# A change to a kernel

A Trainium2 kernel in raw Bass. Each change is traced through the code before it is run; then its result is given, and at the end why.

## The inputs

From the reference program:

~~~python
D_MODEL = 2048
BATCH = 1
SEQ = 512
DEPTH = 1
CHUNK = 64
D_MIX = D_MODEL
SB_HEADS = 8
SB_HEAD_DIM = 128
D_SB = SB_HEADS * SB_HEAD_DIM
POOL_WINDOWS = (2, 4, 8, 16)
POOL_GROUPS = len(POOL_WINDOWS)
D_POOL = D_MIX - D_SB
POOL_GROUP = D_POOL // POOL_GROUPS
D_IN = 4 * D_SB + 2 * D_POOL
Q_BLOCK = 128
EPS = 1e-6
kernel_name = "hybrid_stickbreak_pool_block"
_drawn_inputs = setup_inputs
def setup_inputs(seed: int = 0) -> dict:
    key = jax.random.key(seed)
    ks = jax.random.split(key, 8)
    x = jax.random.normal(ks[0], (BATCH, SEQ, D_MODEL), jnp.float32)
    pre_norm_gain = 1.0 + 0.05 * jax.random.normal(ks[1], (DEPTH, D_MODEL), jnp.float32)
    w_in = jax.random.normal(ks[2], (DEPTH, D_MODEL, D_IN), jnp.float32) * D_MODEL ** -0.5
    w_pool = jax.random.normal(ks[3], (DEPTH, POOL_GROUPS, POOL_GROUP, POOL_GROUP), jnp.float32) * POOL_GROUP ** -0.5
    pool_scale = 1.0 + 0.1 * jax.random.normal(ks[4], (DEPTH, D_POOL), jnp.float32)
    w_out = jax.random.normal(ks[5], (DEPTH, D_MIX, D_MODEL), jnp.float32) * D_MIX ** -0.5
    post_norm_gain = 1.0 + 0.05 * jax.random.normal(ks[6], (DEPTH, D_MODEL), jnp.float32)
    return {"x": x, "pre_norm_gain": pre_norm_gain, "w_in": w_in, "w_pool": w_pool,
            "pool_scale": pool_scale, "w_out": w_out, "post_norm_gain": post_norm_gain}
def setup_inputs(seed=0):
    import zlib
    import numpy as np
    out = dict(_drawn_inputs(seed))
    spreads = {}
    factors = {}
    for name, (base, spread) in spreads.items():
        noise = np.random.default_rng([zlib.crc32(name.encode()), seed]).standard_normal(out[name].shape)
        drawn = base * np.exp(spread * noise) if base else spread * noise
        out[name] = __import__('jax').numpy.asarray(drawn.astype(out[name].dtype))
    for name, factor in factors.items():
        out[name] = (out[name] * factor).astype(out[name].dtype)
    return out
~~~

## The kernel

This version passes the check below. Parts that the changes do not touch are left out, as marked.

~~~python
from contextlib import ExitStack
import concourse.bass as bass
from concourse import mybir
F32 = mybir.dt.float32
F32R = mybir.dt.float32r
ACT = mybir.ActivationFunctionType
ALU = mybir.AluOpType
AX_X = mybir.AxisListType.X
P = 128
BANK = 512
SEQ = 512
D = 2048
KT = D // P
HEADS = 8
HD = 128
D_SB = HEADS * HD
GROUPS = 4
WINDOWS = (2, 4, 8, 16)
MAX_WINDOW = WINDOWS[-1]
TT = SEQ // P
CHUNK = 2048
KC = CHUNK // BANK
KK = KT // KC
V_CHUNKS = (D_SB // BANK) * KK
PER_HEAD = 5
HEAD_CHUNKS = PER_HEAD * HEADS
OUT_CHUNKS = (D // BANK) * KK
SCALE = float(HD) ** -0.5
EPS = 1e-6
WIDTH = [SEQ - P * b for b in range(TT)]
START = [0, BANK, 2 * BANK, BANK + WIDTH[1]]
TRI_COLS = sum(WIDTH)
def hybrid_layer(nc, xT, x, pre_gain, w_v, w_heads, w_pool, pool_scale, w_out, post_gain, out):
    with ExitStack() as ctx:
        def sb(name, shape, dt=F32, scope=ctx):
            return scope.enter_context(nc.sbuf_tensor(name, shape, dt))
        def sem(name):
            return ctx.enter_context(nc.semaphore(name))
        act_hi = sb("act_hi", [P, KT * SEQ], F32R)
        act_lo = sb("act_lo", [P, KT * SEQ], F32R)
        w_hi = [sb(f"w_hi{i}", [P, CHUNK], F32R) for i in range(2)]
        w_lo = [sb(f"w_lo{i}", [P, CHUNK], F32R) for i in range(2)]
        w_raw = [sb(f"w_raw{i}", [P, CHUNK]) for i in range(2)]
        mix = sb("mix", [P, KT * SEQ])
# ... lines 45 to 51 left out
        pool_scale_col = sb("pool_scale_col", [P, 2 * GROUPS])
# ... lines 53 to 84 left out
        ps = ctx.enter_context(nc.psum_tensor("ps", [P, 8 * BANK], F32))
        def bank(i):
            return ps[:, i * BANK:(i + 1) * BANK]
        ROWS = 0
        scores = ps[:, 0:TRI_COLS]
        Y = 3
        ACC = 4
        POOL = 6
        ms_ps = ps[:, POOL * BANK:POOL * BANK + TT]
        rstd_ps = bank(POOL + 1)
        small_loaded = sem("small_loaded")
        rows_gain_loaded = sem("rows_gain_loaded")
        X_PIECES = [(0, 2), (2, 4), (4, 8), (8, 12), (12, 16)]
        x_loaded = [sem(f"x_loaded{i}") for i in range(len(X_PIECES))]
        raw_loaded = [sem(f"raw_loaded{i}") for i in range(2)]
        wp_loaded = sem("wp_loaded")
        out_stored = sem("out_stored")
        w_hi_done = sem("w_hi_done")
        w_split = sem("w_split")
        chunk_done = sem("chunk_done")
        x_hi_done = sem("x_hi_done")
        x_split = sem("x_split")
# ... lines 107 to 137 left out
        y_done = sem("y_done")
        y_free = sem("y_free")
# ... lines 140 to 145 left out
        gate_done = sem("gate_done")
# ... lines 147 to 154 left out
        pool_free = sem("pool_free")
        mix_hi_done = sem("mix_hi_done")
        mix_split = sem("mix_split")
        rows_done = sem("rows_done")
        rows_free = sem("rows_free")
        rows_squared = sem("rows_squared")
        out_summed = sem("out_summed")
        out_ms_ready = sem("out_ms_ready")
        out_rstd_ready = sem("out_rstd_ready")
        final_done = sem("final_done")
        POOL_CONSTS = 4
        H0 = V_CHUNKS
        O0 = V_CHUNKS + HEAD_CHUNKS
        N_CHUNKS = O0 + OUT_CHUNKS
        def act_tile(t, k):
            return t[:, k * SEQ:(k + 1) * SEQ]
        block = ctx.enter_context(nc.Block())
        @block.sync
        def _(sp):
            for n in range(V_CHUNKS):
                if n >= 2:
                    sp.wait_ge(w_split, n - 1)
                sp.dma_start(w_raw[n % 2][:, :], w_v[n]).then_inc(raw_loaded[n % 2], 16)
                if n == 0:
                    sp.dma_start(pool_scale_col[:, :], pool_scale).then_inc(small_loaded, 16)
                if n == 3:
                    sp.dma_start(post_gain_rows[:, :],
                                 post_gain.partition_broadcast(P)).then_inc(rows_gain_loaded, 16)
            with sp.Fori(0, HEADS // 2) as i:
                for j in range(2):
                    for m in range(PER_HEAD):
                        at = PER_HEAD * j + m
                        n = H0 + 2 * PER_HEAD * i + at
                        sp.wait_ge(w_split, n - 1)
                        sp.dma_start(w_raw[at % 2][:, :],
                                     w_heads[2 * PER_HEAD * i + at]).then_inc(raw_loaded[at % 2], 16)
                        if m == 1:
                            sp.wait_ge(wp_ready, 2 * i + j + 1)
                            sp.dma_start(wp_raw[:, :], w_pool[2 * i + j]).then_inc(wp_loaded, 16)
            with sp.Fori(0, OUT_CHUNKS // 4) as dc:
                for kk in range(4):
                    sp.wait_ge(w_split, O0 + 4 * dc + kk - 1)
                    sp.dma_start(w_raw[kk % 2][:, :], w_out[4 * dc + kk]).then_inc(raw_loaded[kk % 2], 16)
            for s in range(2):
                sp.wait_ge(w_split, N_CHUNKS - 1 + s)
                sp.dma_start(w_raw[s][:, :], x[s]).then_inc(raw_loaded[s], 16)
            for s in range(TT):
                for half in range(2):
                    sp.wait_ge(final_done, 2 * s + half + 1)
                    a = half * D // 2
                    sp.dma_start(out[s][:, a:a + D // 2],
                                 mix[:, s * D + a:s * D + a + D // 2]).then_inc(out_stored, 16)
                if s + 2 < TT:
                    sp.dma_start(w_raw[s % 2][:, :], x[s + 2]).then_inc(raw_loaded[s % 2], 16)
            sp.wait_ge(out_stored, 16 * 2 * TT)
        @block.scalar
        def _(act):
            act.dma_start(pre_gain_col[:, :], pre_gain).then_inc(small_loaded, 16)
            for i, (a, b) in enumerate(X_PIECES):
                act.dma_start(mix[:, a * SEQ:b * SEQ], xT[:, a * SEQ:b * SEQ]).then_inc(x_loaded[i], 16)
            act.preload_act_table_set("natural_log_exp_and_others")
            def w_hi_of(n, raw, slot, count):
                act.wait_ge(raw_loaded[raw], 16 * count)
                act.activation(w_hi[slot][:, :], w_raw[raw][:, :], ACT.Copy).then_inc(w_hi_done, 1)
            def x_hi_of(piece):
                act.wait_ge(x_loaded[piece], 16)
                for k in range(*X_PIECES[piece]):
                    act.activation(act_tile(act_hi, k), act_tile(mix, k), ACT.Copy,
                                   scale=pre_gain_col[:, k:k + 1]).then_inc(x_hi_done, 1)
            def square_of(k):
                if k >= 3:
                    act.wait_ge(ss_added, k - 2)
                dst = ss_part[:, :] if k == 0 else square[k % 2]
                act.activation(dst, act_tile(mix, k), ACT.Square).then_inc(squared, 1)
            act.wait_ge(small_loaded, 32)
            x_hi_of(0)
            w_hi_of(0, 0, 0, 1)
            x_hi_of(1)
            x_hi_of(2)
            w_hi_of(1, 1, 1, 1)
            x_hi_of(3)
            x_hi_of(4)
            for k in range(KT // 2):
                square_of(k)
            for n in range(V_CHUNKS):
                act.wait_ge(chunk_done, n + 1)
                w_hi_of(n + 2, n % 2, n % 2, (n + 2) // 2 + 1)
                if n == 0:
                    for k in range(KT // 2, KT):
                        square_of(k)
            def gate(h, which):
                n = 2 * h + which + 1
                act.wait_ge(gate_drained, n + 1)
                act.activation(work[:, :], drained[:, :], ACT.Abs).then_inc(gate_abs, 1)
                act.wait_ge(gate_abs, n)
                act.activation(work[:, :], work[:, :], ACT.Exp, scale=-1.0).then_inc(gate_exp, 1)
                act.wait_ge(gate_exp, n)
                act.activation(work[:, :], work[:, :], ACT.Ln, bias=1.0).then_inc(gate_ln, 1)
                act.wait_ge(gate_logsig, n)
                act.activation(work[:, :], work[:, :], ACT.Exp).then_inc(gate_sig, 1)
            with act.Fori(0, HEADS // 2) as i:
                for j in range(2):
                    h = 2 * i + j
                    for m in range(PER_HEAD):
                        at = PER_HEAD * j + m
                        n = H0 + 2 * PER_HEAD * i + at
                        act.wait_ge(chunk_done, n + 1)
                        w_hi_of(n + 2, at % 2, at % 2, PER_HEAD * i + (H0 + at + 2) // 2 + 1)
                        if m == 1:
                            act.wait_ge(scores_done, h + 1)
                            act.activation(tri[:, :], scores, ACT.Abs).then_inc(z_abs, 1)
                            act.wait_ge(z_abs, h + 1)
                            act.activation(tri[:, :], tri[:, :], ACT.Exp, scale=-1.0).then_inc(z_exp, 1)
                            act.wait_ge(z_exp, h + 1)
                            act.activation(tri[:, :], tri[:, :], ACT.Ln, bias=1.0).then_inc(z_ln, 1)
                        if m == 2:
                            act.wait_ge(softplus_masked, 2 * h + 2)
                            act.activation(tri_hi[:, :], tri[:, :], ACT.Copy).then_inc(softplus_hi, 1)
                            gate(h, 0)
                        if m == 3:
                            act.wait_ge(logits_done, h + 1)
                            act.activation(tri[:, :], scores, ACT.Exp).then_inc(weights_exp, 1)
                            act.wait_ge(weights_masked, 2 * h + 2)
                            act.activation(tri_hi[:, :], tri[:, :], ACT.Copy).then_inc(weights_hi, 1)
                        if m == 4:
                            gate(h, 1)
            act.wait_ge(gate_done, 1 + 2 * HEADS)
            for k in range(KT):
                if k == KT - 2:
                    act.wait_ge(pool_free, 1 + 2 * GROUPS)
                act.activation(act_tile(act_hi, k), act_tile(mix, k), ACT.Copy).then_inc(mix_hi_done, 1)
            def rows_square(s, dc):
                act.activation(bank(ACC + s), bank(ROWS + s), ACT.Square,
                               accum_out=out_ss[:, bass.ds(4 * s + dc, 1)]).then_inc(rows_squared, 1)
            with act.Fori(0, 3) as dc:
                for kk in range(KK):
                    n = O0 + KK * dc + kk
                    if kk == 3:
                        for s in range(TT - 1):
                            act.wait_ge(rows_done, 3 * (2 + dc) + s + 1)
                            rows_square(s, dc)
                    act.wait_ge(chunk_done, n + 1)
                    w_hi_of(n + 2, kk % 2, kk % 2, 2 * dc + (O0 + kk + 2) // 2 + 1)
                rows_square(TT - 1, dc)
            for i in (2, 3):
                n = N_CHUNKS - 4 + i
                w_hi_of(n, i % 2, i, n // 2 + 1)
            for s in range(TT):
                act.wait_ge(rows_done, 3 * 5 + s + 1)
                rows_square(s, 3)
        @block.vector
        def _(dve):
            for free in (u_drained, gate_drained, gate_done, y_free, pool_free, wp_ready):
# ... lines 308 to 313 left out
            VEC = 3 + GROUPS
            def w_lo_of(n, raw, slot):
                dve.wait_ge(w_hi_done, n + 1)
                dve.tensor_tensor(w_lo[slot][:, :], w_raw[raw][:, :], w_hi[slot][:, :].bitcast(F32),
                                  ALU.subtract).then_inc(w_split, 1)
            def x_lo_of(piece):
                for k in range(*X_PIECES[piece]):
                    dve.wait_ge(x_hi_done, k + 1)
                    dve.scalar_tensor_tensor(act_tile(act_lo, k), act_tile(mix, k),
                                             pre_gain_col[:, k:k + 1],
                                             act_tile(act_hi, k).bitcast(F32),
                                             ALU.mult, ALU.subtract).then_inc(x_split, 1)
            def add_square(k):
                dve.wait_ge(squared, k + 1)
                if k >= 2:
                    dve.wait_ge(ss_added, k - 1)
                dve.tensor_tensor(ss_part[:, :], ss_part[:, :], square[k % 2],
                                  ALU.add).then_inc(ss_added, 1)
            dve.wait_ge(small_loaded, 32)
            x_lo_of(0)
            w_lo_of(0, 0, 0)
            x_lo_of(1)
            x_lo_of(2)
            w_lo_of(1, 1, 1)
            x_lo_of(3)
            x_lo_of(4)
            for k in range(1, KT // 2):
                add_square(k)
            dve.wait_ge(pool_const, 1)
            dve.reciprocal(positions[:, :], positions[:, :]).then_inc(vec_const, 1)
            dve.wait_ge(vec_const, VEC + 1)
            for g, w in enumerate(WINDOWS):
                dve.tensor_scalar(count_fix[:, g * MAX_WINDOW:(g + 1) * MAX_WINDOW], positions[:, :],
                                  float(w), 1.0, ALU.mult, ALU.max).then_inc(vec_const, 1)
            def v_rows_of(g, s):
                if s < TT - 1:
                    dve.wait_ge(rows_done, 3 * g + s + 1)
                else:
                    dve.wait_ge(chunk_done, KK * (g + 1))
                ins = dve.tensor_scalar(v_rows[:, s * D_SB + g * BANK:s * D_SB + (g + 1) * BANK],
                                        bank(ROWS + s), rstd_col[:, s:s + 1], None, ALU.mult)
                ins.then_inc(rows_free, 1)
            for n in range(V_CHUNKS):
                w_lo_of(n + 2, n % 2, n % 2)
# ... lines 358 to 371 left out
                if n == 3:
                    dve.wait_ge(rstd_spread, 1)
                    dve.tensor_copy(rstd_rows[:, :], rstd_ps).then_inc(rstd_ready, 1)
                    dve.memset(cumsum[:, 0:MAX_WINDOW], 0.0).then_inc(vec_const, 1)
                if n == V_CHUNKS - 2:
                    for s in range(TT):
                        v_rows_of(1, s)
            dve.wait_ge(rstd_ready, 2)
            dve.wait_ge(rows_free, 2 * TT)
            dve.wait_ge(vec_const, VEC + 2 + GROUPS)
            def drain_qk(at, n, count, hi, lo, scale):
                dve.wait_ge(chunk_done, n + 1)
                if hi is q_hi:
                    dve.wait_ge(gate_done, count)
                else:
                    dve.wait_ge(qk_ready, count - 1)
# ... lines 388 to 392 left out
                dve.tensor_tensor(lo[:, :], drained[:, :], hi[:, :].bitcast(F32),
                                  ALU.subtract).then_inc(qk_ready, 1)
            def drain_gate(at, n):
                dve.wait_ge(chunk_done, n + 1)
                dve.tensor_tensor(drained[:, :], bank(ACC + at % 2), rstd_rows[:, :],
                                  ALU.mult).then_inc(gate_drained, 1)
            def gate(h, which, tile):
                n = 2 * h + which + 1
                dve.wait_ge(gate_ln, n)
                dve.scalar_tensor_tensor(work[:, :], drained[:, :], 0.0, work[:, :],
                                         ALU.min, ALU.subtract).then_inc(gate_logsig, 1)
                dve.wait_ge(gate_sig, n)
                dve.tensor_tensor(mix[:, bass.ds(tile * SEQ, SEQ)], drained[:, :], work[:, :],
                                  ALU.mult).then_inc(gate_done, 1)
            with dve.Fori(0, HEADS // 2) as i:
                lagged = dve.snap(dve.to_reg(MAX_WINDOW - (2 << i)), min_val=0, max_val=MAX_WINDOW - 2)
                for j in range(2):
                    h = 2 * i + j
                    at = PER_HEAD * j
                    n = H0 + 2 * PER_HEAD * i + at
                    drain_qk(at, n, 2 * h + 1, q_hi, q_lo, SCALE)
                    w_lo_of(n + 2, at % 2, at % 2)
# ... lines 415 to 424 left out
                    dve.tensor_tensor(tri_lo[:, :], tri[:, :], tri_hi[:, :].bitcast(F32),
                                      ALU.subtract).then_inc(softplus_ready, 1)
                    dve.wait_ge(v_hi_done, h + 1)
                    dve.tensor_tensor(q_lo[:, :].rearrange("p (b d) -> p b d", b=TT),
                                      v_rows[:, :].rearrange("p (b c) -> p b c", b=TT)
                                      [:, :, bass.ds(h * HD, HD)],
                                      q_hi[:, :].rearrange("p (b d) -> p b d", b=TT).bitcast(F32),
                                      ALU.subtract).then_inc(v_ready, 1)
                    dve.wait_ge(wp_hi_done, h + 1)
                    dve.tensor_tensor(k_lo[:, 0:2 * P], wp_raw[:, :], k_hi[:, 0:2 * P].bitcast(F32),
                                      ALU.subtract).then_inc(wp_ready, 1)
                    gate(h, 0, h)
                    at, n = at + 1, n + 1
                    dve.wait_ge(chunk_done, n + 1)
                    dve.wait_ge(gate_done, 2 * h + 2)
                    dve.tensor_tensor(drained[:, :], bank(ACC + at % 2), rstd_rows[:, :],
                                      ALU.mult).then_inc(u_drained, 1)
# ... lines 442 to 446 left out
                    dve.tensor_tensor(work[:, :], cumsum[:, MAX_WINDOW:],
                                      cumsum[:, bass.ds(lagged, SEQ)],
                                      ALU.subtract).then_inc(u_window, 1)
                    dve.wait_ge(u_window, h + 1)
                    dve.tensor_tensor(work[:, 0:MAX_WINDOW], work[:, 0:MAX_WINDOW],
# ... lines 452 to 454 left out
                    dve.scalar_tensor_tensor(work[:, :], work[:, :], inv_window[:, bass.ds(i, 1)],
                                             drained[:, :], ALU.mult, ALU.subtract).then_inc(u_mixed, 1)
                    dve.wait_ge(u_mixed, h + 1)
                    dve.tensor_copy(mixed_hi[:, :], work[:, :]).then_inc(mixed_hi_done, 1)
                    dve.wait_ge(mixed_hi_done, h + 1)
                    dve.tensor_tensor(mixed_lo[:, :], work[:, :], mixed_hi[:, :].bitcast(F32),
                                      ALU.subtract).then_inc(mixed_ready, 1)
                    dve.wait_ge(weights_hi, h + 1)
                    dve.tensor_tensor(tri_lo[:, :], tri[:, :], tri_hi[:, :].bitcast(F32),
                                      ALU.subtract).then_inc(weights_ready, 1)
                    at, n = at + 1, n + 1
                    dve.wait_ge(mixed_ready, h + 1)
                    drain_gate(at, n)
                    w_lo_of(n + 2, at % 2, at % 2)
                    dve.wait_ge(y_done, h + 1)
                    dve.tensor_tensor(mix[:, bass.ds(h * SEQ, SEQ)], bank(Y),
                                      mix[:, bass.ds(h * SEQ, SEQ)], ALU.mult).then_inc(y_free, 1)
                    gate(h, 1, HEADS + h)
                    if j == 1:
                        dve.wait_ge(pool_done, i + 1)
                        dve.wait_ge(gate_done, 2 * h + 3)
                        for t in range(2):
                            rows = mix[:, bass.ds((HEADS + 2 * i + t) * SEQ, SEQ)]
                            dve.scalar_tensor_tensor(rows, bank(POOL + t),
                                                     pool_scale_col[:, bass.ds(2 * i + t, 1)], rows,
                                                     ALU.mult, ALU.mult).then_inc(pool_free, 1)
            for k in range(KT):
                dve.wait_ge(mix_hi_done, k + 1)
                dve.tensor_tensor(act_tile(act_lo, k), act_tile(mix, k),
                                  act_tile(act_hi, k).bitcast(F32),
                                  ALU.subtract).then_inc(mix_split, 1)
            def rows_gain(s, dc):
                dve.tensor_tensor(mix[:, bass.ds(s * D + dc * BANK, BANK)], bank(ROWS + s),
                                  post_gain_rows[:, bass.ds(dc * BANK, BANK)],
                                  ALU.mult).then_inc(rows_free, 1)
            dve.wait_ge(rows_gain_loaded, 16)
            dve.wait_ge(mix_split, KT)
            with dve.Fori(0, 3) as dc:
                for kk in range(KK):
                    n = O0 + KK * dc + kk
                    if kk == 3:
                        for s in range(TT - 1):
                            dve.wait_ge(rows_squared, 4 * dc + s + 1)
                            rows_gain(s, dc)
                    w_lo_of(n + 2, kk % 2, kk % 2)
                dve.wait_ge(rows_squared, 4 * dc + TT)
                rows_gain(TT - 1, dc)
            for i in (2, 3):
                w_lo_of(N_CHUNKS - 4 + i, i % 2, i)
            for s in range(TT):
                dve.wait_ge(rows_squared, 12 + s + 1)
                rows_gain(s, 3)
                dve.tensor_reduce(out_ms[:, s:s + 1], out_ss[:, 4 * s:4 * s + 4], AX_X,
                                  ALU.add).then_inc(out_summed, 1)
                dve.wait_ge(out_summed, s + 1)
                dve.tensor_scalar(out_ms[:, s:s + 1], out_ms[:, s:s + 1], 1.0 / D, EPS,
                                  ALU.mult, ALU.add).then_inc(out_ms_ready, 1)
                dve.wait_ge(out_rstd_ready, s + 1)
                dve.wait_ge(raw_loaded[s % 2], 16 * (N_CHUNKS // 2 + s // 2 + 1))
                dve.wait_ge(rows_free, 2 * TT + 12 + s + 1)
                for half in range(2):
                    rows = mix[:, s * D + half * D // 2:s * D + (half + 1) * D // 2]
                    dve.scalar_tensor_tensor(rows, rows, out_rstd[:, s:s + 1],
                                             w_raw[s % 2][:, half * D // 2:(half + 1) * D // 2],
                                             ALU.mult, ALU.add).then_inc(final_done, 1)
        @block.gpsimd
        def _(pool):
            pool.iota(positions[:, :], [[1, MAX_WINDOW]], base=1, channel_multiplier=0,
                      allow_small_or_imprecise_dtypes=True).then_inc(pool_const, 1)
            pool.memset(eye, 0.0).then_inc(eye_ready, 1)
            pool.wait_ge(eye_ready, 1)
            pool.affine_select(out=eye, in_=eye, compare_op=ALU.not_equal, fill=1.0, base=0,
                               pattern=[[-1, P]], channel_multiplier=1).then_inc(eye_ready, 1)
            pool.memset(fill, -1.0).then_inc(pool_const, 1)
            pool.wait_ge(pool_const, 2)
            pool.tensor_copy(neg_ones[:, :], fill).then_inc(pool_const, 1)
            pool.affine_select(out=neg_tri[:, :], in_=fill, compare_op=ALU.is_ge, fill=0.0, base=0,
                               pattern=[[-1, P]], channel_multiplier=1).then_inc(pool_const, 1)
            pool.wait_ge(ms_ready, 1)
            pool.wait_ge(vec_const, 1)
            pool.tensor_tensor(rstd_col[:, :], ms_col[:, :], neg_half[:, 0:1].to_broadcast([P, TT]),
                               ALU.pow).then_inc(rstd_ready, 1)
            def mask(done):
                for first, step in ((START[0], START[1] - START[0]), (START[3], START[2] - START[3])):
                    sq = tri[:, first:first + 2 * step].rearrange("p (b c) -> p b c", b=2)[:, :, 0:P]
                    pool.affine_select(out=sq, in_=sq, compare_op=ALU.is_gt, fill=0.0, base=0,
                                       pattern=[[0, 2], [1, P]], channel_multiplier=-1).then_inc(done, 1)
            with pool.Fori(0, HEADS // 2) as i:
                for j in range(2):
                    h = 2 * i + j
                    pool.wait_ge(scores_done, h + 1)
                    pool.tensor_copy(q_hi[:, :].rearrange("p (b d) -> p b d", b=TT),
                                     v_rows[:, :].rearrange("p (b c) -> p b c", b=TT)
                                     [:, :, bass.ds(h * HD, HD)]).then_inc(v_hi_done, 1)
                    pool.wait_ge(wp_loaded, 16 * (h + 1)).then_inc(pool_woken, 1)
                    pool.tensor_copy(k_hi[:, 0:2 * P], wp_raw[:, :]).then_inc(wp_hi_done, 1)
                    pool.wait_ge(softplus_done, h + 1).then_inc(pool_woken, 1)
                    mask(softplus_masked)
                    pool.wait_ge(weights_exp, h + 1).then_inc(pool_woken, 1)
                    mask(weights_masked)
            for s in range(TT):
                pool.wait_ge(out_ms_ready, s + 1)
                pool.tensor_tensor(out_rstd[:, s:s + 1], out_ms[:, s:s + 1], neg_half[:, 0:1],
                                   ALU.pow).then_inc(out_rstd_ready, 1)
        @block.tensor
        def _(pe):
            def three(dst, sta, mov, first, last):
                pe.matmul(dst, sta[0], mov[0], start=first, stop=False, skip_group_check=True)
                pe.matmul(dst, sta[0], mov[1], start=False, stop=False, skip_group_check=True)
                return pe.matmul(dst, sta[1], mov[0], start=False, stop=last, skip_group_check=True)
            def both(pair, a, b):
                return pair[0][:, a:b], pair[1][:, a:b]
            acts = (act_hi, act_lo)
            ws = list(zip(w_hi, w_lo))
            def rows_tile(s, kk, slot):
                for k in range(KC):
                    a = (kk * KC + k) * SEQ + s * P
                    mm = three(bank(ROWS + s), both(acts, a, a + P),
                               both(ws[slot], k * BANK, (k + 1) * BANK),
                               kk == 0 and k == 0, kk == KK - 1 and k == KC - 1)
                return mm
            for g in range(2):
                for kk in range(KK):
                    n = KK * g + kk
                    pe.wait_ge(w_split, n + 1)
                    if g == 0:
                        pe.wait_ge(x_split, KC * (kk + 1))
                    for s in range(TT):
                        if kk == 0 and g == 1:
                            pe.wait_ge(rows_free, s + 1)
                        mm = rows_tile(s, kk, n % 2)
                        if kk == KK - 1 and s < TT - 1:
                            mm.then_inc(rows_done, 1)
                    mm.then_inc(chunk_done, 1)
                    if n == 2:
                        pe.wait_ge(ss_added, KT - 1)
                        pe.wait_ge(vec_const, 3)
                        for s in range(TT):
                            mm = pe.matmul(ms_ps[:, s:s + 1], ss_part[:, s * P:(s + 1) * P],
                                           ones_col[:, 0:1], start=True, stop=True)
                        mm.then_inc(ms_summed, 1)
                    if n == 3:
                        pe.wait_ge(diag_ready, TT)
                        pe.matmul(rstd_ps, ones_sq, rstd_diag, start=True,
                                  stop=True).then_inc(rstd_spread, 1)
            def column_tiles(at, k0, k1):
                for k in range(k0, k1):
                    mm = three(bank(ACC + at % 2), both(ws[at % 2], k * P, (k + 1) * P),
                               both(acts, k * SEQ, (k + 1) * SEQ), k == 0, k == KT - 1)
                return mm
            def tri_part(b, skip=0):
                return START[b] + skip * P, START[b] + WIDTH[b]
            def qk(h):
                pe.wait_ge(qk_ready, 2 * h + 2)
                for b in range(TT):
                    a, z = tri_part(b)
                    mm = three(ps[:, a:z], both((k_hi, k_lo), b * P, (b + 1) * P),
                               both((q_hi, q_lo), b * P, SEQ), b < 3, False)
                mm.then_inc(scores_done, 1)
            def suffix_sums(h):
                pe.wait_ge(softplus_ready, h + 1)
                for b in range(TT):
                    for later in range(b, TT):
                        a, z = tri_part(b, later - b)
                        src, end = tri_part(later)
                        sta = neg_tri if later == b else neg_ones
                        pe.matmul(ps[:, a:z], sta[:, :], tri_hi[:, src:end], start=False,
                                  stop=False, skip_group_check=True)
                        mm = pe.matmul(ps[:, a:z], sta[:, :], tri_lo[:, src:end], start=False,
                                       stop=later == TT - 1, skip_group_check=True)
                mm.then_inc(logits_done, 1)
            def weighted_values(h):
                pe.wait_ge(weights_ready, h + 1)
                pe.wait_ge(v_ready, h + 1)
                pe.wait_ge(y_free, h + 1)
                for b in range(TT):
                    a, z = tri_part(b)
                    mm = three(bank(Y)[:, b * P:], both((q_hi, q_lo), b * P, (b + 1) * P),
                               both((tri_hi, tri_lo), a, z), b == 0, b == TT - 1)
                mm.then_inc(y_done, 1)
            def pool_tiles(i, j):
                pe.wait_ge(mixed_ready, 2 * i + j + 1)
                pe.wait_ge(wp_ready, 2 * i + j + 2)
                if j == 0:
                    pe.wait_ge(pool_free, 2 * i + 1)
                for t in range(2):
                    mm = three(bank(POOL + t), both((k_hi, k_lo), t * P, (t + 1) * P),
                               both((mixed_hi, mixed_lo), 0, SEQ), j == 0, j == 1)
                if j == 1:
                    mm.then_inc(pool_done, 1)
            pe.wait_ge(pool_const, POOL_CONSTS)
            with pe.Fori(0, HEADS // 2) as i:
                for j in range(2):
                    h = 2 * i + j
                    for m in range(PER_HEAD):
                        at = PER_HEAD * j + m
                        n = H0 + 2 * PER_HEAD * i + at
                        pe.wait_ge(w_split, n + 1)
                        if m == 0:
                            pe.wait_ge(u_drained, h + 1)
# ... lines 655 to 662 left out
                        if m == 2:
                            column_tiles(at, 0, KT // 2)
                            qk(h)
                            column_tiles(at, KT // 2, KT).then_inc(chunk_done, 1)
                        else:
                            column_tiles(at, 0, KT).then_inc(chunk_done, 1)
                        if m == 3:
                            suffix_sums(h)
                    weighted_values(h)
                    pool_tiles(i, j)
            with pe.Fori(0, 3) as dc:
                for kk in range(KK):
                    n = O0 + KK * dc + kk
                    pe.wait_ge(w_split, n + 1)
                    pe.wait_ge(mix_split, KC * (kk + 1))
                    for s in range(TT):
                        if kk == 0:
                            pe.wait_ge(rows_free, 4 * dc + s + 5)
                        mm = rows_tile(s, kk, kk % 2)
                        if kk == KK - 1 and s < TT - 1:
                            mm.then_inc(rows_done, 1)
                    mm.then_inc(chunk_done, 1)
            for s in range(TT):
                pe.wait_ge(rows_free, 4 * 3 + s + 5)
                for kk in range(KK):
                    if s == 0:
                        pe.wait_ge(w_split, N_CHUNKS - KK + kk + 1)
                    mm = rows_tile(s, kk, kk)
                mm.then_inc(rows_done, 1)
def kernel(x, pre_norm_gain, w_in, w_pool, pool_scale, w_out, post_norm_gain):
    import numpy as np
    import concourse.bacc as bacc
    from concourse.bass_utils import run_bass_kernel_spmd
    x, w_in, w_out = np.asarray(x)[0], np.asarray(w_in)[0], np.asarray(w_out)[0]
    w_pool = np.asarray(w_pool)[0]
    def features_first(a):
        return a.reshape(-1, P, a.shape[-1]).transpose(1, 0, 2)
    def moving(w):
        c = w.reshape(KT // KC, KC, P, -1, BANK).transpose(3, 0, 2, 1, 4)
        return c.reshape(-1, P, CHUNK)
    parts = w_in.reshape(KT, P, 6, HEADS, P).transpose(3, 2, 1, 0, 4)
    heads = parts[:, [0, 1, 3, 4, 5]].reshape(HEAD_CHUNKS, P, CHUNK)
    arrays = {
        "xT": features_first(x.T).reshape(P, KT * SEQ),
        "x": x.reshape(TT, P, D),
        "pre_gain": np.asarray(pre_norm_gain).reshape(KT, P).T,
        "w_v": moving(w_in[:, 2 * D_SB:3 * D_SB]),
        "w_heads": heads,
        "w_pool": w_pool.reshape(2 * GROUPS, P, 2 * P),
        "pool_scale": np.asarray(pool_scale).reshape(2 * GROUPS, P).T,
        "w_out": moving(w_out),
        "post_gain": np.asarray(post_norm_gain).reshape(D),
    }
    arrays = {name: np.ascontiguousarray(a) for name, a in arrays.items()}
    nc = bacc.Bacc("TRN2", target_bir_lowering=False, num_devices=1)
    args = {name: nc.dram_tensor(name, a.shape, F32, kind="ExternalInput").ap()
            for name, a in arrays.items()}
    out = nc.dram_tensor("out", (TT, P, D), F32, kind="ExternalOutput").ap()
    hybrid_layer(nc, out=out, **args)
    result = run_bass_kernel_spmd(nc, [arrays], core_ids=[0])
    return result.results[0]["out"].reshape(1, SEQ, D)
~~~

## The check

Each version is built for the chip and then run in the instruction-level simulator with its race detector on. The run must end, and the outputs must be finite and agree with the reference within bounds. A version can fail by a data race, a semaphore race, a deadlock, NaN or inf, wrong values, a read of memory that it has not written, or a refusal by the build. The simulator fills memory that was never written with NaN and refuses most reads of bytes that still belong to an earlier tile.

## Change 1, to the kernel above

~~~diff
--- before.py
+++ after.py
@@ -93,10 +93,15 @@
         ms_ps = ps[:, POOL * BANK:POOL * BANK + TT]
         rstd_ps = bank(POOL + 1)
         small_loaded = sem("small_loaded")
+        scale_loaded = sem("scale_loaded")
         rows_gain_loaded = sem("rows_gain_loaded")
-        X_PIECES = [(0, 2), (2, 4), (4, 8), (8, 12), (12, 16)]
+        X_PIECES = [(0, 1), (1, 2), (2, 4), (4, 8), (8, 12), (12, 16)]
+        W0_PIECES = [(0, 1), (1, 2), (2, 4)]
         x_loaded = [sem(f"x_loaded{i}") for i in range(len(X_PIECES))]
         raw_loaded = [sem(f"raw_loaded{i}") for i in range(2)]
+        w0_loaded = [sem(f"w0_loaded{i}") for i in range(len(W0_PIECES))]
+        w0_hi_done = sem("w0_hi_done")
+        w0_split = sem("w0_split")
         wp_loaded = sem("wp_loaded")
         out_stored = sem("out_stored")
         w_hi_done = sem("w_hi_done")
@@ -163,20 +168,26 @@
         out_rstd_ready = sem("out_rstd_ready")
         final_done = sem("final_done")
         POOL_CONSTS = 4
+        LAST_SLOTS = (0, 2, 3, 1)
         H0 = V_CHUNKS
         O0 = V_CHUNKS + HEAD_CHUNKS
         N_CHUNKS = O0 + OUT_CHUNKS
+        def raw_loads(n, slot):
+            return n // 2 + slot
         def act_tile(t, k):
             return t[:, k * SEQ:(k + 1) * SEQ]
         block = ctx.enter_context(nc.Block())
         @block.sync
         def _(sp):
-            for n in range(V_CHUNKS):
+            for i, (a, b) in enumerate(W0_PIECES):
+                sp.dma_start(w_raw[0][:, a * BANK:b * BANK],
+                             w_v[0][:, a * BANK:b * BANK]).then_inc(w0_loaded[i], 16)
+            for n in range(1, V_CHUNKS):
                 if n >= 2:
                     sp.wait_ge(w_split, n - 1)
                 sp.dma_start(w_raw[n % 2][:, :], w_v[n]).then_inc(raw_loaded[n % 2], 16)
-                if n == 0:
-                    sp.dma_start(pool_scale_col[:, :], pool_scale).then_inc(small_loaded, 16)
+                if n == 1:
+                    sp.dma_start(pool_scale_col[:, :], pool_scale).then_inc(scale_loaded, 16)
                 if n == 3:
                     sp.dma_start(post_gain_rows[:, :],
                                  post_gain.partition_broadcast(P)).then_inc(rows_gain_loaded, 16)
@@ -226,19 +237,21 @@
                     act.wait_ge(ss_added, k - 2)
                 dst = ss_part[:, :] if k == 0 else square[k % 2]
                 act.activation(dst, act_tile(mix, k), ACT.Square).then_inc(squared, 1)
-            act.wait_ge(small_loaded, 32)
-            x_hi_of(0)
-            w_hi_of(0, 0, 0, 1)
-            x_hi_of(1)
-            x_hi_of(2)
-            w_hi_of(1, 1, 1, 1)
+            act.wait_ge(small_loaded, 16)
+            for i, (a, b) in enumerate(W0_PIECES):
+                x_hi_of(i)
+                act.wait_ge(w0_loaded[i], 16)
+                act.activation(w_hi[0][:, a * BANK:b * BANK], w_raw[0][:, a * BANK:b * BANK],
+                               ACT.Copy).then_inc(w0_hi_done if b < KC else w_hi_done, 1)
             x_hi_of(3)
+            w_hi_of(1, 1, 1, raw_loads(1, 1))
             x_hi_of(4)
+            x_hi_of(5)
             for k in range(KT // 2):
                 square_of(k)
             for n in range(V_CHUNKS):
                 act.wait_ge(chunk_done, n + 1)
-                w_hi_of(n + 2, n % 2, n % 2, (n + 2) // 2 + 1)
+                w_hi_of(n + 2, n % 2, n % 2, raw_loads(n + 2, n % 2))
                 if n == 0:
                     for k in range(KT // 2, KT):
                         square_of(k)
@@ -252,14 +265,20 @@
                 act.activation(work[:, :], work[:, :], ACT.Ln, bias=1.0).then_inc(gate_ln, 1)
                 act.wait_ge(gate_logsig, n)
                 act.activation(work[:, :], work[:, :], ACT.Exp).then_inc(gate_sig, 1)
-            with act.Fori(0, HEADS // 2) as i:
+            def mix_hi(*tiles):
+                for k in tiles:
+                    act.activation(act_tile(act_hi, k), act_tile(mix, k),
+                                   ACT.Copy).then_inc(mix_hi_done, 1)
+            def head_pair(i, last=False):
                 for j in range(2):
                     h = 2 * i + j
                     for m in range(PER_HEAD):
                         at = PER_HEAD * j + m
                         n = H0 + 2 * PER_HEAD * i + at
                         act.wait_ge(chunk_done, n + 1)
-                        w_hi_of(n + 2, at % 2, at % 2, PER_HEAD * i + (H0 + at + 2) // 2 + 1)
+                        if last and at == 2 * PER_HEAD - 1:
+                            mix_hi(*range(KC))
+                        w_hi_of(n + 2, at % 2, at % 2, PER_HEAD * i + raw_loads(H0 + at + 2, at % 2))
                         if m == 1:
                             act.wait_ge(scores_done, h + 1)
                             act.activation(tri[:, :], scores, ACT.Abs).then_inc(z_abs, 1)
@@ -278,27 +297,36 @@
                             act.activation(tri_hi[:, :], tri[:, :], ACT.Copy).then_inc(weights_hi, 1)
                         if m == 4:
                             gate(h, 1)
-            act.wait_ge(gate_done, 1 + 2 * HEADS)
-            for k in range(KT):
-                if k == KT - 2:
-                    act.wait_ge(pool_free, 1 + 2 * GROUPS)
-                act.activation(act_tile(act_hi, k), act_tile(mix, k), ACT.Copy).then_inc(mix_hi_done, 1)
+            with act.Fori(0, HEADS // 2 - 1) as i:
+                head_pair(i)
+            head_pair(HEADS // 2 - 1, last=True)
+            mix_hi(*range(KC, HEADS - 1))
+            act.wait_ge(y_free, 1 + HEADS)
+            mix_hi(*range(HEADS - 1, KT - 2))
+            act.wait_ge(pool_free, 1 + 2 * GROUPS)
+            mix_hi(KT - 2, KT - 1)
             def rows_square(s, dc):
                 act.activation(bank(ACC + s), bank(ROWS + s), ACT.Square,
                                accum_out=out_ss[:, bass.ds(4 * s + dc, 1)]).then_inc(rows_squared, 1)
-            with act.Fori(0, 3) as dc:
+            def rows_round(dc, last):
                 for kk in range(KK):
                     n = O0 + KK * dc + kk
+                    if last and kk == 3:
+                        w_hi_of(n + 2, 1, 2, raw_loads(N_CHUNKS - 3, 1))
+                        w_hi_of(n + 3, 0, 3, raw_loads(N_CHUNKS - 2, 0))
                     if kk == 3:
                         for s in range(TT - 1):
                             act.wait_ge(rows_done, 3 * (2 + dc) + s + 1)
                             rows_square(s, dc)
                     act.wait_ge(chunk_done, n + 1)
-                    w_hi_of(n + 2, kk % 2, kk % 2, 2 * dc + (O0 + kk + 2) // 2 + 1)
+                    if last and kk == 3:
+                        w_hi_of(n + 4, 1, 1, raw_loads(N_CHUNKS - 1, 1))
+                    else:
+                        w_hi_of(n + 2, kk % 2, kk % 2, 2 * dc + raw_loads(O0 + kk + 2, kk % 2))
                 rows_square(TT - 1, dc)
-            for i in (2, 3):
-                n = N_CHUNKS - 4 + i
-                w_hi_of(n, i % 2, i, n // 2 + 1)
+            with act.Fori(0, 2) as dc:
+                rows_round(dc, False)
+            rows_round(2, True)
             for s in range(TT):
                 act.wait_ge(rows_done, 3 * 5 + s + 1)
                 rows_square(s, 3)
@@ -329,14 +357,17 @@
                     dve.wait_ge(ss_added, k - 1)
                 dve.tensor_tensor(ss_part[:, :], ss_part[:, :], square[k % 2],
                                   ALU.add).then_inc(ss_added, 1)
-            dve.wait_ge(small_loaded, 32)
-            x_lo_of(0)
-            w_lo_of(0, 0, 0)
-            x_lo_of(1)
-            x_lo_of(2)
+            dve.wait_ge(small_loaded, 16)
+            for i, (a, b) in enumerate(W0_PIECES):
+                x_lo_of(i)
+                dve.wait_ge(*((w0_hi_done, i + 1) if b < KC else (w_hi_done, 1)))
+                dve.tensor_tensor(w_lo[0][:, a * BANK:b * BANK], w_raw[0][:, a * BANK:b * BANK],
+                                  w_hi[0][:, a * BANK:b * BANK].bitcast(F32),
+                                  ALU.subtract).then_inc(w0_split if b < KC else w_split, 1)
+            x_lo_of(3)
             w_lo_of(1, 1, 1)
-            x_lo_of(3)
             x_lo_of(4)
+            x_lo_of(5)
             for k in range(1, KT // 2):
                 add_square(k)
             dve.wait_ge(pool_const, 1)
@@ -376,6 +407,7 @@
                 if n == V_CHUNKS - 2:
                     for s in range(TT):
                         v_rows_of(1, s)
+            dve.wait_ge(scale_loaded, 16)
             dve.wait_ge(rstd_ready, 2)
             dve.wait_ge(rows_free, 2 * TT)
             dve.wait_ge(vec_const, VEC + 2 + GROUPS)
@@ -404,8 +436,13 @@
                 dve.wait_ge(gate_sig, n)
                 dve.tensor_tensor(mix[:, bass.ds(tile * SEQ, SEQ)], drained[:, :], work[:, :],
                                   ALU.mult).then_inc(gate_done, 1)
-            with dve.Fori(0, HEADS // 2) as i:
-                lagged = dve.snap(dve.to_reg(MAX_WINDOW - (2 << i)), min_val=0, max_val=MAX_WINDOW - 2)
+            def mix_lo(*tiles):
+                for k in tiles:
+                    dve.wait_ge(mix_hi_done, k + 1)
+                    dve.tensor_tensor(act_tile(act_lo, k), act_tile(mix, k),
+                                      act_tile(act_hi, k).bitcast(F32),
+                                      ALU.subtract).then_inc(mix_split, 1)
+            def head_pair(i, lagged, last=False):
                 for j in range(2):
                     h = 2 * i + j
                     at = PER_HEAD * j
@@ -465,6 +502,8 @@
                     at, n = at + 1, n + 1
                     dve.wait_ge(mixed_ready, h + 1)
                     drain_gate(at, n)
+                    if last and j == 1:
+                        mix_lo(*range(KC))
                     w_lo_of(n + 2, at % 2, at % 2)
                     dve.wait_ge(y_done, h + 1)
                     dve.tensor_tensor(mix[:, bass.ds(h * SEQ, SEQ)], bank(Y),
@@ -478,29 +517,36 @@
                             dve.scalar_tensor_tensor(rows, bank(POOL + t),
                                                      pool_scale_col[:, bass.ds(2 * i + t, 1)], rows,
                                                      ALU.mult, ALU.mult).then_inc(pool_free, 1)
-            for k in range(KT):
-                dve.wait_ge(mix_hi_done, k + 1)
-                dve.tensor_tensor(act_tile(act_lo, k), act_tile(mix, k),
-                                  act_tile(act_hi, k).bitcast(F32),
-                                  ALU.subtract).then_inc(mix_split, 1)
+            with dve.Fori(0, HEADS // 2 - 1) as i:
+                head_pair(i, dve.snap(dve.to_reg(MAX_WINDOW - (2 << i)), min_val=0,
+                                      max_val=MAX_WINDOW - 2))
+            head_pair(HEADS // 2 - 1, MAX_WINDOW - WINDOWS[-1], last=True)
+            mix_lo(*range(KC, KT))
             def rows_gain(s, dc):
                 dve.tensor_tensor(mix[:, bass.ds(s * D + dc * BANK, BANK)], bank(ROWS + s),
                                   post_gain_rows[:, bass.ds(dc * BANK, BANK)],
                                   ALU.mult).then_inc(rows_free, 1)
             dve.wait_ge(rows_gain_loaded, 16)
             dve.wait_ge(mix_split, KT)
-            with dve.Fori(0, 3) as dc:
+            def rows_round(dc, last):
                 for kk in range(KK):
                     n = O0 + KK * dc + kk
+                    if last and kk == 3:
+                        w_lo_of(n + 2, 1, 2)
+                        w_lo_of(n + 3, 0, 3)
                     if kk == 3:
                         for s in range(TT - 1):
                             dve.wait_ge(rows_squared, 4 * dc + s + 1)
                             rows_gain(s, dc)
-                    w_lo_of(n + 2, kk % 2, kk % 2)
+                    if last and kk == 3:
+                        w_lo_of(n + 4, 1, 1)
+                    else:
+                        w_lo_of(n + 2, kk % 2, kk % 2)
                 dve.wait_ge(rows_squared, 4 * dc + TT)
                 rows_gain(TT - 1, dc)
-            for i in (2, 3):
-                w_lo_of(N_CHUNKS - 4 + i, i % 2, i)
+            with dve.Fori(0, 2) as dc:
+                rows_round(dc, False)
+            rows_round(2, True)
             for s in range(TT):
                 dve.wait_ge(rows_squared, 12 + s + 1)
                 rows_gain(s, 3)
@@ -510,7 +556,7 @@
                 dve.tensor_scalar(out_ms[:, s:s + 1], out_ms[:, s:s + 1], 1.0 / D, EPS,
                                   ALU.mult, ALU.add).then_inc(out_ms_ready, 1)
                 dve.wait_ge(out_rstd_ready, s + 1)
-                dve.wait_ge(raw_loaded[s % 2], 16 * (N_CHUNKS // 2 + s // 2 + 1))
+                dve.wait_ge(raw_loaded[s % 2], 16 * raw_loads(N_CHUNKS + s, s % 2))
                 dve.wait_ge(rows_free, 2 * TT + 12 + s + 1)
                 for half in range(2):
                     rows = mix[:, s * D + half * D // 2:s * D + (half + 1) * D // 2]
@@ -576,15 +622,27 @@
             for g in range(2):
                 for kk in range(KK):
                     n = KK * g + kk
-                    pe.wait_ge(w_split, n + 1)
-                    if g == 0:
-                        pe.wait_ge(x_split, KC * (kk + 1))
-                    for s in range(TT):
-                        if kk == 0 and g == 1:
-                            pe.wait_ge(rows_free, s + 1)
-                        mm = rows_tile(s, kk, n % 2)
-                        if kk == KK - 1 and s < TT - 1:
-                            mm.then_inc(rows_done, 1)
+                    if n < 2:
+                        for k in range(KC):
+                            if n == 0 and k < KC // 2:
+                                pe.wait_ge(w0_split, k + 1)
+                            else:
+                                pe.wait_ge(w_split, n + 1)
+                            pe.wait_ge(x_split, n * KC + k + 1)
+                            for s in range(TT):
+                                a = (n * KC + k) * SEQ + s * P
+                                mm = three(bank(ROWS + s), both(acts, a, a + P),
+                                           both(ws[n], k * BANK, (k + 1) * BANK),
+                                           n == 0 and k == 0, False)
+                    else:
+                        pe.wait_ge(w_split, n + 1)
+                        pe.wait_ge(x_split, min(KT, KC * (n + 1)))
+                        for s in range(TT):
+                            if kk == 0 and g == 1:
+                                pe.wait_ge(rows_free, s + 1)
+                            mm = rows_tile(s, kk, n % 2)
+                            if kk == KK - 1 and s < TT - 1:
+                                mm.then_inc(rows_done, 1)
                     mm.then_inc(chunk_done, 1)
                     if n == 2:
                         pe.wait_ge(ss_added, KT - 1)
@@ -687,7 +745,7 @@
                 for kk in range(KK):
                     if s == 0:
                         pe.wait_ge(w_split, N_CHUNKS - KK + kk + 1)
-                    mm = rows_tile(s, kk, kk)
+                    mm = rows_tile(s, kk, LAST_SLOTS[kk])
                 mm.then_inc(rows_done, 1)
 def kernel(x, pre_norm_gain, w_in, w_pool, pool_scale, w_out, post_norm_gain):
     import numpy as np
~~~

### Trace

1. The hunks in order.
   - Semaphores: adds `scale_loaded`, `w0_loaded[0..2]`, `w0_hi_done`, `w0_split` and a sixth `x_loaded`; X_PIECES is cut finer.
   - `LAST_SLOTS` and `raw_loads(n, slot) = n // 2 + slot` are added.
   - SP: chunk 0 arrives in three pieces; `pool_scale_col` moves to `scale_loaded`.
   - ACT prologue: chunk 0 is converted by pieces, and counts use `raw_loads`.
   - ACT heads: a function, last pair unrolled, `mix_hi(0..3)` inside it; the wait for `gate_done` 17 is removed.
   - ACT output rounds: last round unrolled, chunks 61 and 62 sent early to slots 2 and 3, chunk 63 to slot 1.
   - DVE: mirrors all of this; `mix_lo(0..3)` runs before the last `w_lo_of`, `y_done` wait and `gate`.
   - DVE tail: the wait for x uses `raw_loads`.
   - PE: chunks 0 and 1 run k-outer over banks 0 to 3; the last four chunks use `LAST_SLOTS`.

2. Load counts. V_CHUNKS = 8, HEAD_CHUNKS = 40, OUT_CHUNKS = 16, so H0 = 8, O0 = 48, N_CHUNKS = 64. Slot 0 no longer counts chunk 0: chunk 2 needs 1 load, and `raw_loads(2, 0)` = 1. Slot 1: chunk 1 gives 1, chunk 9 gives 5 (chunks 1, 3, 5, 7, 9). Head trip i: chunk 10i + at + 10 gives 5i + 5 + at // 2 + slot, matching. For x[0], slot 0 has 31 chunks plus one, and `raw_loads(64, 0)` = 32; x[3] gives 33 + 1 = 34, being 32 + 2. The counts agree.

3. First chunk. Can PE read a piece of `w_lo[0]` before it exists? k = 0 waits `w0_split` 1, k = 1 waits 2, k = 2 and 3 wait `w_split` 1, which the piece (2, 4) raises. `x_split` waits run 1 to 4, then 5 to 8 for chunk 1. DVE waits `w0_hi_done` 1, 2, then `w_hi_done` 1; ACT raised those after each `w0_loaded[i]`. SP reloads `w_raw[0]` for chunk 2 after `w_split` 1, the last DVE reader on a FIFO engine. Every piece has its wait.

4. Accumulation with k outer. Does a start clear another open group? Each s has its own bank, and start is true only at n == 0 and k == 0. The Trainium skill's PSUM page says a first matmul clears bits only in its own bank and quadrants. Chunks 2 and 3 go through `rows_tile` with kk = 2, 3, so start is false and the stop comes at kk = 3. Sums are intact.

5. Small loads. `small_loaded` 16 now means only `pre_gain`, all that the prologue uses. `pool_scale_col` is read in the head pairs after `dve.wait_ge(scale_loaded, 16)`. Closed.

6. Last output round, dc = 2, n = 56 to 59. At kk = 2 ACT converts chunk 60 to slot 0. At kk = 3 it takes 61 (slot 2) and 62 (slot 3). SP loads 61 after `w_split` 60 and 62 after `w_split` 61; DVE makes 61 at kk = 2, before its own new waits, so no cycle. Chunk 63 enters slot 1 after `chunk_done` 60, which ends chunk 59's use of it. `w_hi_done` still rises in chunk order to 64. PE reads slots 0, 2, 3, 1. The declarations of slots 2 and 3 are left out; they were already indexed before. Nothing fails on the printed lines.

7. Early `mix_hi`: are `act_hi` tiles 0 to 3 free and `mix` tiles 0 to 3 final? At at = 9, n = 47, ACT has waited `chunk_done` 48, PE's last column tiles. `weighted_values(6)` came earlier and waited `y_free` 7, the initial one plus h = 0 to 5, so tiles 0 to 3 are multiplied. Tiles 4 to 6 follow `gate(7, 1)`, whose `gate_logsig` 16 comes after the multiply for h = 7 on DVE; tile 7 waits `y_free` 9; tiles 14 and 15 wait `pool_free` 9. The data read here is final.

8. The unrolled operands. With i = 3, `lagged` is 16 - 16 = 0, equal to the old 16 - (2 << 3). Integer starts in `bass.ds` already occur, as in `rows_square(s, 3)`. These agree.

9. The removed wait on ACT also held PE back, through `mix_hi_done` and `mix_split`. What now holds PE's first output chunk, n = 48? Its waits are `pe.wait_ge(w_split, n + 1)` = 49, `pe.wait_ge(mix_split, KC * (kk + 1))` = 4 and `pe.wait_ge(rows_free, 4 * dc + s + 5)` = 5 to 8. `rows_free` reached 8 in the V phase (two groups of four `v_rows_of`), so it holds nothing.

10. Where does `mix_split` 4 come? DVE at h = 7 runs `drain_gate(at, n)`, then `mix_lo(*range(KC))`, raising `mix_split` to 4, then `w_lo_of(49)`, and only then `dve.wait_ge(y_done, h + 1)` and the multiply whose PSUM operand is `bank(Y)`. `w_split` 49 belongs to chunk 48, earlier still than chunk 49's 50, wherever its unprinted line stands. So all of kk = 0's waits can be met before that multiply has run.

11. Do the banks meet? `ROWS = 0`, so s = 3 writes `bank(ROWS + 3)`, bank 3; `Y = 3`. PE's order is `weighted_values(7)`, raising `y_done` 8, then `pool_tiles(3, 1)`, then chunk 48 with s = 0 to 3. `pool_tiles` at j = 1 waits `mixed_ready` 8 and `wp_ready` 9, both raised before the multiply; its `pool_free` wait is for j = 0 only. `weighted_values(7)` waited `y_free` 8, the multiply for h = 6. No PE wait for `y_free` 9 or anything later on DVE stands before s = 3. Unprinted PE lines in the head loop cannot supply it: they precede `weighted_values(7)`, whose result the multiply needs.

12. Was this ordered before? `mix_split` 4 then needed `mix_hi_done`, which followed ACT's wait for `gate_done` 17, raised by `gate(7, 1)` after the multiply. That chain is cut. The matmul at kk = 0, s = 3, k = 0 starts a group in bank 3 while DVE's read of bank 3 for h = 7 is unordered with it. The skill's PSUM page makes a TensorE write and a VectorE read of one bank and quadrant at the same time an error.

13. The other early banks: banks 0 to 2 hold scores (1280 columns), last read by ACT's Exp before `weights_ready` 8, which PE waited for. Only bank 3 is exposed.

14. Forecast: counts, pieces and slots hold; no cycle is found. The missing order on bank 3 exists on every schedule, even one where the multiply happens to finish during s = 0 to 2, so the race detector should report PE's write against DVE's read of `bank(Y)`. Wrong values would be a later consequence.

Verdict before the run: it fails with a data race (chance of passing: 4 in 100).

### Result

The version failed with a data race.

~~~text
PsumBankConflict: PSUM bank conflict (core 0): PE WRITE(ps) and the earlier DVE READ(ps) both use PSUM bank 3, partitions 0-31, and nothing orders them: the earlier instruction is DVE instruction #318 and engine PE is only synchronized with DVE instructions through #316.
Prior Instruction I-1277 : DVE TensorTensor wait:S[y_done]>=8 out=[dt.float32@mix_set+3584:[[8192, 128], [1, 512]]] in=[dt.float32@ps_set+1536:[[4096, 128], [1, 512]], dt.float32@mix_set+3584:[[8192, 128], [1, 512]]] op=AluOpType.mult  update:S[y_free]++1
Current Instruction I-2661 :  PE Matmult wait:S[rows_free]>=R[PE_tmp_2658] out=[dt.float32@ps_set+1536:[[4096, 128], [1, 512]]] in=[dt.float32r@w_hi0_set:[[2048, 128], [1, 512]], dt.float32r@act_hi_set+384:[[8192, 128], [1, 128]]] start_tensor_calc=True stop_tensor_calc=False tile_size=(128, 128) tile_position=(0, 0) 
~~~

## Trying a fix

Steps 9 to 12 found this fault: DVE #318 is the h = 7 multiply reading `bank(Y)`, waiting `y_done` 8; PE's I-2661 writes `bank(ROWS + 3)`, bank 3. PE needs `y_free` 9, placed at s = 3 so that banks 0 to 2 remain early.

~~~diff
--- before.py
+++ after.py
@@ -737,4 +737,6 @@
                         if kk == 0:
                             pe.wait_ge(rows_free, 4 * dc + s + 5)
+                            if s == Y - ROWS:
+                                pe.wait_ge(y_free, 1 + HEADS)
                         mm = rows_tile(s, kk, kk % 2)
                         if kk == KK - 1 and s < TT - 1:
~~~

`y_free` 9 is the initial increment plus eight multiplies, the last being the bank 3 read, so it orders PE's write. DVE reaches that multiply needing only `y_done` 8, early `mix_hi` and chunk 49's weights, none of which needs PE's s = 3, so no cycle forms. Rounds dc = 1 and 2 find the count already met. The remaining risk is a second fault in the unprinted slots 2 and 3, now filled earlier; their former users appear finished. Chance of passing: 92 in 100.

The patched version passed the check.

The run confirms that `y_free` 9 before s = 3 orders the pair and that no deadlock follows; the patched version was not run on a chip. It cures the fault, giving up only the overlap of s = 3 and later with the multiply. The "needing only" in the text of the fix is false: DVE also waits for `chunk_done` 48 and `weights_hi` 8, among others. Its view of slots 2 and 3 guessed at left-out lines, and the initial increment of `y_free` also stands in left-out lines. This check asked for no other mending.

## Why change 1 failed

The deciding rule, in the message and on the Trainium skill's PSUM page, is that a TensorE write and a VectorE read of one bank and quadrant need an order. Before the change, ACT's wait for `gate_done` 17 supplied it through `mix_hi_done` and `mix_split`. DVE's program order supplied it too, since every `mix_split` increment stood after the head loop and so after the multiply; moving `mix_lo(*range(KC))` ahead of the multiply took that away. The page says that the chip does not arbitrate: an overlap gives `PSUM_COLLISION` and wrong data. Whether timing makes them overlap was not tested.

The trace in hindsight. Steps 9 to 12 hold and decided it. Recounted: `w_split` 49 for n = 48, `rows_free` 8 after two groups of four, `y_free` 9 in all, 32 loads of slot 0 up to x[0] and 34 loads of slot 1 up to x[3]. Step 10 rightly did not depend on the unprinted place of chunk 48's `w_lo_of`, since the line that raises `w_split` to 50 is printed before the multiply. Step 6 left the declarations of slots 2 and 3 open. The patched version keeps the piecewise first chunk, the load counts and `LAST_SLOTS`; its pass covers them together for this check, and no run tested any of them alone.

To carry over. When a step whose semaphore lets the next matmul phase start is moved ahead of a PSUM evacuation, or a wait on a late semaphore is removed, check for each bank that phase writes that some chain of waits and program order still puts the write after the last read or write of the bank by another engine, including banks reused under another name.
